# Prompt attention scores: ALiBi bias and causal mask accumulated in PSUM by a diagonal matmul, softmax read straight from PSUM, compact quad selector

A Trainium2 kernel in raw Bass, reviewed for correctness before it was run.

## The reference

~~~python
import math
import jax, jax.numpy as jnp
from jax import lax
import numpy as np
D_MODEL = 1024
BATCH = 1
SEQ = 256
DEPTH = 1
DEC_BATCH = 8
DEC_SEQ = 1
PAST_LEN = 2048
PAGE_SIZE = 128
N_HEADS = 8
HEAD_DIM = 64
ATTN_WIDTH = N_HEADS * HEAD_DIM
CONV_CH = D_MODEL // 2
CONV_WIDTH = 31
MOBA_BLOCK = 256
MOBA_TOPK = 3
Q_CHUNK = 16
D_FF = ((8 * D_MODEL // 3 + 255) // 256) * 256
EPS = 1e-6
NEG = -1e30
kernel_name = 'moba_conformer_hybrid_step'
def rms_norm(x, g):
    xf = x.astype(jnp.float32)
    y = xf * lax.rsqrt(jnp.mean(xf * xf, axis=-1, keepdims=True) + EPS)
    return (y * g.astype(jnp.float32)).astype(x.dtype)
def layer_norm(x, g, b):
    xf = x.astype(jnp.float32)
    mu = jnp.mean(xf, axis=-1, keepdims=True)
    var = jnp.mean(jnp.square(xf - mu), axis=-1, keepdims=True)
    y = (xf - mu) * lax.rsqrt(var + EPS)
    return (y * g.astype(jnp.float32) + b.astype(jnp.float32)).astype(x.dtype)
def alibi_slopes():
    return jnp.exp2(-8.0 * jnp.arange(1, N_HEADS + 1, dtype=jnp.float32) / N_HEADS)
def moba_attention(q, k, v, q_offset, slopes):
    B, Sq, H, Dh = q.shape
    T = k.shape[1]
    nb = -(-T // MOBA_BLOCK)
    pad = nb * MOBA_BLOCK - T
    kp = jnp.pad(k, ((0, 0), (0, pad), (0, 0), (0, 0)))
    vp = jnp.pad(v, ((0, 0), (0, pad), (0, 0), (0, 0)))
    kb = kp.reshape(B, nb, MOBA_BLOCK, H, Dh)
    vb = vp.reshape(B, nb, MOBA_BLOCK, H, Dh)
    k_mean = jnp.mean(kb.astype(jnp.float32), axis=2)
    t_q = q_offset + jnp.arange(Sq, dtype=jnp.int32)
    q_blk = t_q // MOBA_BLOCK
    gate = jnp.einsum('bshd,bnhd->bhsn', q.astype(jnp.float32), k_mean)
    fully_past = jnp.arange(nb, dtype=jnp.int32)[None, :] < q_blk[:, None]
    gate = jnp.where(fully_past[None, None], gate, NEG)
    ks = min(MOBA_TOPK, nb)
    _, idx = lax.top_k(gate, ks)
    qc = math.gcd(Q_CHUNK, Sq)
    nc = Sq // qc
    bi = jnp.arange(B)[:, None, None, None]
    hi = jnp.arange(H)[None, :, None, None]
    scale = Dh ** -0.5
    j_pos = jnp.arange(MOBA_BLOCK, dtype=jnp.int32)
    def chunk(ci):
        s0 = ci * qc
        q_c = lax.dynamic_slice_in_dim(q, s0, qc, axis=1).astype(jnp.float32) * scale
        idx_c = lax.dynamic_slice_in_dim(idx, s0, qc, axis=2)
        t_c = q_offset + s0 + jnp.arange(qc, dtype=jnp.int32)
        blk_c = t_c // MOBA_BLOCK
        k_sel = kb[bi, idx_c, :, hi].astype(jnp.float32)
        v_sel = vb[bi, idx_c, :, hi].astype(jnp.float32)
        s_sel = jnp.einsum('bqhd,bhqnjd->bhqnj', q_c, k_sel)
        pos_sel = idx_c[..., None] * MOBA_BLOCK + j_pos
        ok_sel = idx_c[..., None] < blk_c[None, None, :, None, None]
        dist_sel = (t_c[None, None, :, None, None] - pos_sel).astype(jnp.float32)
        s_sel = jnp.where(ok_sel, s_sel - slopes[None, :, None, None, None] * dist_sel, NEG)
        own0 = ((q_offset + s0) // MOBA_BLOCK) * MOBA_BLOCK
        k_own = lax.dynamic_slice_in_dim(kp, own0, MOBA_BLOCK, axis=1).astype(jnp.float32)
        v_own = lax.dynamic_slice_in_dim(vp, own0, MOBA_BLOCK, axis=1).astype(jnp.float32)
        s_own = jnp.einsum('bqhd,bjhd->bhqj', q_c, k_own)
        dist_own = (t_c[:, None] - (own0 + j_pos)[None, :]).astype(jnp.float32)
        s_own = jnp.where(dist_own[None, None] >= 0.0,
                          s_own - slopes[None, :, None, None] * dist_own[None, None], NEG)
        scores = jnp.concatenate([s_sel.reshape(B, H, qc, ks * MOBA_BLOCK), s_own], axis=-1)
        p = jax.nn.softmax(scores, axis=-1)
        p_sel = p[..., :ks * MOBA_BLOCK].reshape(B, H, qc, ks, MOBA_BLOCK)
        p_own = p[..., ks * MOBA_BLOCK:]
        o = (jnp.einsum('bhqnj,bhqnjd->bqhd', p_sel, v_sel)
             + jnp.einsum('bhqj,bjhd->bqhd', p_own, v_own))
        return o.astype(q.dtype)
    out = lax.map(chunk, jnp.arange(nc, dtype=jnp.int32))
    return out.transpose(1, 0, 2, 3, 4).reshape(B, Sq, H * Dh)
def depthwise_causal_conv(buf, w):
    return lax.conv_general_dilated(buf, w, window_strides=(1,), padding='VALID',
                                    dimension_numbers=('NWC', 'WIO', 'NWC'),
                                    feature_group_count=CONV_CH)
def hybrid_layer(x, c, k_past, v_past, conv_past, pos0, w_ada, b_ada, g_norm1, w_in, g_q, g_k,
                 w_attn_proj, w_dwconv, b_dwconv, g_conv_ln, b_conv_ln, w_conv_proj, w_out,
                 g_norm2, w_ffn_in, w_ffn_out):
    B, S, _ = x.shape
    mod = jax.nn.silu(c) @ w_ada + b_ada
    sh1, sc1, gt1, sh2, sc2, gt2 = [m[:, None, :] for m in jnp.split(mod, 6, axis=-1)]
    h = rms_norm(x, g_norm1) * (1.0 + sc1) + sh1
    proj = h @ w_in
    A, C, D = ATTN_WIDTH, CONV_CH, D_MODEL
    q, k, v, glu_a, glu_b, gate_a, gate_c = jnp.split(
        proj, [A, 2 * A, 3 * A, 3 * A + C, 3 * A + 2 * C, 3 * A + 2 * C + D], axis=-1)
    q = rms_norm(q.reshape(B, S, N_HEADS, HEAD_DIM), g_q)
    k = rms_norm(k.reshape(B, S, N_HEADS, HEAD_DIM), g_k)
    v = v.reshape(B, S, N_HEADS, HEAD_DIM)
    k_all = jnp.concatenate([k_past, k], axis=1)
    v_all = jnp.concatenate([v_past, v], axis=1)
    attn = moba_attention(q, k_all, v_all, pos0, alibi_slopes()) @ w_attn_proj
    u = glu_a * jax.nn.sigmoid(glu_b)
    conv_in = jnp.concatenate([conv_past, u], axis=1)
    cv = depthwise_causal_conv(conv_in, w_dwconv) + b_dwconv
    cv = jax.nn.silu(layer_norm(cv, g_conv_ln, b_conv_ln)) @ w_conv_proj
    mix = (jax.nn.sigmoid(gate_a) * attn + jax.nn.sigmoid(gate_c) * cv) @ w_out
    x = x + gt1 * mix
    h2 = rms_norm(x, g_norm2) * (1.0 + sc2) + sh2
    f_g, f_u = jnp.split(h2 @ w_ffn_in, 2, axis=-1)
    x = x + gt2 * ((jax.nn.silu(f_g) * f_u) @ w_ffn_out)
    return x, k, v, conv_in[:, -(CONV_WIDTH - 1):]
def setup_inputs(seed: int = 0) -> dict:
    key = jax.random.key(seed)
    ks = jax.random.split(key, 24)
    f32 = jnp.float32
    n_pages = PAST_LEN // PAGE_SIZE
    n_used = DEC_BATCH * n_pages
    n_phys = n_used + max(1, n_used // 4)
    nrm = lambda k, shape, s: jax.random.normal(k, shape, f32) * s
    page_table = jax.random.permutation(ks[0], n_phys)[:n_used].reshape(DEC_BATCH, n_pages).astype(jnp.int32)
    w_in_cols = 3 * ATTN_WIDTH + 2 * CONV_CH + 2 * D_MODEL
    return {
        'x_prompt': nrm(ks[1], (BATCH, SEQ, D_MODEL), 1.0),
        'x_sample': nrm(ks[2], (DEC_BATCH, DEC_SEQ, D_MODEL), 1.0),
        'cache_k': nrm(ks[3], (n_phys, PAGE_SIZE, N_HEADS, HEAD_DIM), 1.0),
        'cache_v': nrm(ks[4], (n_phys, PAGE_SIZE, N_HEADS, HEAD_DIM), 1.0),
        'state_conv': nrm(ks[5], (DEC_BATCH, CONV_WIDTH - 1, CONV_CH), 0.5),
        'page_table': page_table,
        'c_prompt': nrm(ks[6], (BATCH, D_MODEL), 1.0),
        'c_sample': nrm(ks[7], (DEC_BATCH, D_MODEL), 1.0),
        'w_ada': nrm(ks[8], (D_MODEL, 6 * D_MODEL), 0.5 * D_MODEL ** -0.5),
        'b_ada': nrm(ks[9], (6 * D_MODEL,), 0.01),
        'g_norm1': 1.0 + nrm(ks[10], (D_MODEL,), 0.02),
        'w_in': nrm(ks[11], (D_MODEL, w_in_cols), D_MODEL ** -0.5),
        'g_q': 1.0 + nrm(ks[12], (HEAD_DIM,), 0.02),
        'g_k': 1.0 + nrm(ks[13], (HEAD_DIM,), 0.02),
        'w_attn_proj': nrm(ks[14], (ATTN_WIDTH, D_MODEL), ATTN_WIDTH ** -0.5),
        'w_dwconv': nrm(ks[15], (CONV_WIDTH, 1, CONV_CH), CONV_WIDTH ** -0.5),
        'b_dwconv': nrm(ks[16], (CONV_CH,), 0.01),
        'g_conv_ln': 1.0 + nrm(ks[17], (CONV_CH,), 0.02),
        'b_conv_ln': nrm(ks[18], (CONV_CH,), 0.01),
        'w_conv_proj': nrm(ks[19], (CONV_CH, D_MODEL), CONV_CH ** -0.5),
        'w_out': nrm(ks[20], (D_MODEL, D_MODEL), D_MODEL ** -0.5),
        'g_norm2': 1.0 + nrm(ks[21], (D_MODEL,), 0.02),
        'w_ffn_in': nrm(ks[22], (D_MODEL, 2 * D_FF), D_MODEL ** -0.5),
        'w_ffn_out': nrm(ks[23], (D_FF, D_MODEL), D_FF ** -0.5),
    }
def reference(x_prompt, x_sample, cache_k, cache_v, state_conv, page_table, c_prompt, c_sample,
              w_ada, b_ada, g_norm1, w_in, g_q, g_k, w_attn_proj, w_dwconv, b_dwconv,
              g_conv_ln, b_conv_ln, w_conv_proj, w_out, g_norm2, w_ffn_in, w_ffn_out):
    weights = (w_ada, b_ada, g_norm1, w_in, g_q, g_k, w_attn_proj, w_dwconv, b_dwconv,
               g_conv_ln, b_conv_ln, w_conv_proj, w_out, g_norm2, w_ffn_in, w_ffn_out)
    B = x_prompt.shape[0]
    DB = x_sample.shape[0]
    k_past0 = jnp.zeros((B, 0, N_HEADS, HEAD_DIM), x_prompt.dtype)
    v_past0 = jnp.zeros((B, 0, N_HEADS, HEAD_DIM), x_prompt.dtype)
    conv0 = jnp.zeros((B, CONV_WIDTH - 1, CONV_CH), x_prompt.dtype)
    y_prompt = x_prompt
    for _ in range(DEPTH):
        y_prompt, k_prompt, v_prompt, conv_prompt = hybrid_layer(
            y_prompt, c_prompt, k_past0, v_past0, conv0, 0, *weights)
    k_past = cache_k[page_table].reshape(DB, -1, N_HEADS, HEAD_DIM)
    v_past = cache_v[page_table].reshape(DB, -1, N_HEADS, HEAD_DIM)
    y_sample = x_sample
    for _ in range(DEPTH):
        y_sample, k_sample, v_sample, conv_sample = hybrid_layer(
            y_sample, c_sample, k_past, v_past, state_conv, PAST_LEN, *weights)
    return (y_prompt, y_sample, k_prompt, v_prompt, conv_prompt, k_sample, v_sample, conv_sample)
_drawn_inputs = setup_inputs
def setup_inputs(seed=0):
    import zlib
    import numpy as np
    out = dict(_drawn_inputs(seed))
    spreads = {}
    factors = {'b_ada': 2.866,
     'g_norm1': 2.821,
     'g_q': 18.507,
     'g_k': 7.813,
     'b_dwconv': 8.0,
     'g_conv_ln': 23.495,
     'b_conv_ln': 48.583,
     'g_norm2': 8.0}
    for name, (base, spread) in spreads.items():
        noise = np.random.default_rng([zlib.crc32(name.encode()), seed]).standard_normal(out[name].shape)
        drawn = base * np.exp(spread * noise) if base else spread * noise
        out[name] = __import__('jax').numpy.asarray(drawn.astype(out[name].dtype))
    for name, factor in factors.items():
        out[name] = (out[name] * factor).astype(out[name].dtype)
    return out
~~~

## The kernel before

This version passed the check below.

Parts that the change does not touch are left out, as marked.

~~~python
from contextlib import ExitStack
import concourse.bass as bass
from concourse import mybir
F32 = mybir.dt.float32
F32R = mybir.dt.float32r
I32 = mybir.dt.int32
U32 = mybir.dt.uint32
ALU = mybir.AluOpType
ACT = mybir.ActivationFunctionType
AX = mybir.AxisListType
P = 128
D = 1024
KD = D // P
S = 256
B = 8
R = S + B
H, DH = 8, 64
A = H * DH
AT = A // P
C = 512
CT = C // P
TAPS = 31
DFF = 2816
FT = DFF // P
PG = 16
CH = 2
PC = PG // CH
QU = 4
STEPS = 4
PER_STEP = PG // STEPS
NB = 8
TOPK = 3
PAST = PG * P
NPHYS = 160
EPS = 1e-6
NEG = -1e30
FAR = 1e33
SLOT = 4096
RING = 3
K_RING = 3
V_ADA, V_G1, V_G2, V_BDW, V_GLN, V_BLN, V_GQ, V_GK, V_ROWS = 0, 48, 56, 64, 68, 72, 76, 77, 78
THIRD = {0: "a2", 1: "b2", 2: "a3", 3: "b3", 4: "g10", 5: "g13"}
FIRST_GATE = (0, 2, 4, 6, 8, 11, 14)
SLOTS = (["ada0", "ada1", "ada2", "ada3", "q", "k", "v", "glu"] + [f"mix{n}" for n in range(B - 1)]
# ... lines 45 to 47 left out
UNITS = ([(f"{name}{t}", slot, t, 0, 4) for name, slot in (("cp", "conv"), ("ap", "attn")) for t in range(8)]
# ... lines 49 to 51 left out
UNIT_RING = 4
AHEAD = UNIT_RING - 1
FIRST_OUT, FIRST_FFN = 2 * KD, 3 * KD
LAST_UNIT = {slot: u for u, (_, slot, _, _, _) in enumerate(UNITS)}
ADA_AFTER = {3: 4, 9: 5, 13: 6, FIRST_OUT + 1: 7, FIRST_OUT + 3: 8, FIRST_OUT + 5: 9}
ADT_AFTER = {5: 4, 11: 5, 15: 6, FIRST_OUT + 2: 7, FIRST_OUT + 4: 8, FIRST_OUT + 6: 9, FIRST_FFN + 5: 10, FIRST_FFN + 9: 11}
TOGETHER = 3
PLACE = dict(zip(SLOTS, [0, 1, 2, 0, 1, 2, 0, 1] + [n % 2 for n in range(B - 1)]))
PLACE.update(conv=2, attn=1, mod4=0, mod5=0, out0=3, mod6=2, out1=4, mod7=0, mod8=2, mod9=0, mod10=3, mod11=4)
PLACE.update({name: (1, 2, 0)[n % 3] for n, name in enumerate(x for x in SLOTS if x[0] == "f")})
BEFORE = {name: next((x for x in reversed(SLOTS[:n]) if PLACE[x] == PLACE[name]), None) for n, name in enumerate(SLOTS)}
LOADS = {name: sum(1 for x in SLOTS[:n + 1] if PLACE[x] == PLACE[name]) for n, name in enumerate(SLOTS)}
FILLS = (["c"] + [f"x{t}" for t in range(8)] + ["vec", "st0", "st1", "adt"]
# ... lines 65 to 83 left out
NUMBER = {name: n for n, name in enumerate(FILLS)}
SPLITS = ([("q", t, f"q{t}") for t in range(1, 4)] + [(x, t, f"{x}{t}") for x in "kv" for t in range(4)]
          + [("glu", 0, "a0"), ("glu", 2, "b0"), ("glu", 1, "a1"), ("glu", 3, "b1")])
SPLIT = {name: n for n, (_, _, name) in enumerate(SPLITS)}
ON_POOL = tuple(name for _, _, name in SPLITS if name != "q2")
ON_DVE = tuple(name for _, _, name in SPLITS if name not in ON_POOL)
PRE_RING = 4
H_BY_DVE = 5
LAST_FILL = {"q": "q3", "k": "k3", "v": "v3", "glu": "b1"}
# ... lines 93 to 95 left out
CONV_RING = 4
CONV_LOOPS = 6
CONV_PART = CT * (TAPS - 1) // CONV_LOOPS
CONV_SPLIT = (6, 6, 8)
def program(nc, x_prompt, x_sample, cache_k, cache_v, state_conv, page_table, c_prompt, c_sample,
# ... lines 101 to 103 left out
    with ExitStack() as ctx:
        def sb(name, shape, dt=F32):
            return ctx.enter_context(nc.sbuf_tensor(name, shape, dt))
        def sb_early(name, shape, dt=F32):
            return early.enter_context(nc.sbuf_tensor(name, shape, dt))
        def pb(name):
            return ctx.enter_context(nc.psum_tensor(name, [P, 512], F32))
        def sem(name):
            return ctx.enter_context(nc.semaphore(name))
        twin = ExitStack()
        wrest = twin.enter_context(nc.sbuf_tensor("wrest", [P, RING, SLOT], F32R))
# ... lines 115 to 120 left out
        prT = sb("prT", [P, 384])
        qsplit = sb("qsplit", [P, A], F32R)
        qsel = sb("qsel", [P, B], F32R)
        ident = sb("ident", [P, P])
        ones = sb("ones", [P, P])
        halves = sb("halves", [P, P])
        quad = sb("quad", [P, QU])
        pageof = sb("pageof", [P, PC])
        stepof = sb("stepof", [P, CH, H])
        inquad = sb("inquad", [P, QU, P], F32R)
        distm = sb("distm", [P, 384])
        slopes = sb("slopes", [P, H])
        dists = sb("dists", [P, PG])
        posal = sb("posal", [2, 2, P], F32R)
        lower = sb("lower", [P, NB, NB])
        vt = sb("vt", [P, V_ROWS + TAPS * CT])
        vec = vt[:, 0:V_ROWS]
        taps = vt[:, V_ROWS:].rearrange("p (t c) -> p t c", c=CT)
        modT = sb("modT", [P, 48, B + 1])
        cT = sb("cT", [P, KD, 32])
# ... lines 141 to 166 left out
        before_loop.enter_context(nc.sbuf_tensor("under1", [P, 15 * 1024], F32))
        phi = before_loop.enter_context(nc.sbuf_tensor("phi", [P, PRE_RING, KD, P], F32R))
        before_loop.enter_context(nc.sbuf_tensor("under2", [P, 12 * R + 2 * A + CT * (TAPS - 1 + R) + 8], F32))
        hsplit = before_loop.enter_context(nc.sbuf_tensor("hsplit", [P, 2 * KD, R], F32R))
# ... lines 171 to 185 left out
        middle.enter_context(nc.sbuf_tensor("splits", [P, 2 * UNIT_RING * 8 * P + 2 * CT * R + 2 * KD * R + 2 * AT * R], F32))
        more = middle.enter_context(nc.sbuf_tensor("more", [P, 2, SLOT], F32))
# ... lines 188 to 254 left out
        rows_by_dve = sem("rows_by_dve")
        sq_ready, sq_used = sem("sq_ready"), sem("sq_used")
        qsq_ready, qsq_summed, qroot_ready, qsn_ready = sem("qsq_ready"), sem("qsq_summed"), sem("qroot_ready"), sem("qsn_ready")
        qs_turned, qlo_ready = sem("qs_turned"), sem("qlo_ready")
        head_root, head_inv, norm_spread, norm_read = sem("head_root"), sem("head_inv"), sem("norm_spread"), sem("norm_read")
        so_ready, u_ready = sem("so_ready"), sem("u_ready")
        hhi_ready, hlo_ready, phi_ready = sem("hhi_ready"), sem("hlo_ready"), sem("phi_ready")
        rest_by_pool, rest_by_dve = sem("rest_by_pool"), sem("rest_by_dve")
        qs_ready, qbc_ready = sem("qs_ready"), sem("qbc_ready")
        scored = sem("scored")
        gs_ready, gst_ready, gate_ready = sem("gs_ready"), sem("gst_ready"), sem("gate_ready")
        pen_ready, mask_ready, prin_ready, chain_zero = sem("pen_ready"), sem("mask_ready"), sem("prin_ready"), sem("chain_zero")
        m1_ready, m1t_ready, dg_ready, mb_ready = sem("m1_ready"), sem("m1t_ready"), sem("dg_ready"), sem("mb_ready")
        s2_ready, e_ready, es_ready, tot_ready = sem("s2_ready"), sem("e_ready"), sem("es_ready"), sem("tot_ready")
        own_ready, ownrow_ready, ownt_ready = sem("own_ready"), sem("ownrow_ready"), sem("ownt_ready")
        p_ready, pvm_ready, pv_ready, o_ready = sem("p_ready"), sem("pvm_ready"), sem("pv_ready"), sem("o_ready")
        ps_ready, pb_ready, pe_ready, pn_ready = sem("ps_ready"), sem("pb_ready"), sem("pe_ready"), sem("pn_ready")
        pt_ready, pc_ready, po_ready, pp_ready = sem("pt_ready"), sem("pc_ready"), sem("po_ready"), sem("pp_ready")
        ln_c, ln_s, cv_ready = sem("ln_c"), sem("ln_s"), sem("cv_ready")
# ... lines 274 to 320 left out
        def _(sp):
            def load(name):
                dst = slot_at(name)
                before = BEFORE[name]
                if name == "conv":
                    sp.wait_ge(k_used, STEPS // CH * (CH * B - 1))
                if name == "mod4":
                    sp.wait_ge(v_full[CH - 1], 16 * B)
                if name == "out0":
                    sp.wait_ge(v_used, CH * B)
                if name == "out1":
                    sp.wait_ge(pp_ready, B)
# ... lines 333 to 341 left out
                kind, num = name.rstrip("0123456789"), int(name[len(name.rstrip("0123456789")):] or 0)
                def cols(w, c0, n_):
                    return w[:, c0:c0 + n_].rearrange("(k p) n -> p k n", p=P)
                glu0 = 3 * A
# ... lines 346 to 392 left out
        def _(pool):
# ... lines 394 to 400 left out
            g.affine_select(out=ident[:, :], in_=ident[:, :], compare_op=ALU.not_equal, fill=1.0,
                            base=0, pattern=[[-1, P]], channel_multiplier=1).then_inc(consts, 1)
            pool.wait_ge(consts, 1)
            step(g.memset(ones[:, :], 1.0))
# ... lines 405 to 411 left out
            g.iota(lanes[:, :], pattern=[[0, PC], [1, P // PC]], base=0, channel_multiplier=0,
                   allow_small_or_imprecise_dtypes=True).then_inc(lanes_ready, 1)
            pool.wait_ge(lanes_ready, 1)
            for r0, a, n in ((V_ADA, b_ada, 48), (V_G1, g_norm1, 8), (V_G2, g_norm2, 8), (V_BDW, b_dwconv, 4),
                             (V_GLN, g_conv_ln, 4), (V_BLN, b_conv_ln, 4)):
                pool.dma_start(vecn[r0:r0 + n, :], a.rearrange("(t p) -> t p", p=P)).then_inc(vec_in, 16)
            for r0, a in ((V_GQ, g_q), (V_GK, g_k)):
                for e in range(2):
                    pool.dma_start(vecn[r0:r0 + 1, DH * e:DH * e + DH], a.rearrange("(o d) -> o d", o=1))\
                        .then_inc(vec_in, 16)
            pool.dma_start(tapn, w_dwconv.rearrange("t o (c p) -> (t o c) p", p=P)).then_inc(vec_in, 16)
            for t in range(2):
                pool.dma_start(stn[:, t, :], state_conv[4 * t:4 * t + 4].rearrange("b t c -> (b t) c")).then_inc(st_in, 16)
            step(g.iota(distm[:, 0:P], pattern=[[-1, P]], base=0, channel_multiplier=1,
                        allow_small_or_imprecise_dtypes=True))
            step(g.iota(distm[:, P:384], pattern=[[-1, 2 * P]], base=P, channel_multiplier=1,
                        allow_small_or_imprecise_dtypes=True))
            step(g.affine_select(out=distm[:, 0:P], in_=distm[:, 0:P], compare_op=ALU.is_ge, fill=FAR,
                                 base=0, pattern=[[-1, P]], channel_multiplier=1))
            step(g.affine_select(out=distm[:, P:384], in_=distm[:, P:384], compare_op=ALU.is_ge, fill=FAR,
                                 base=P, pattern=[[-1, 2 * P]], channel_multiplier=1))
            for h in range(H):
                step(g.memset(slopes[:, h:h + 1], -2.0 ** (-8.0 * (h + 1) / H)))
            two = slice(0, 2)
            step(g.iota(dists[two, :].rearrange("p (c j) -> p c j", c=CH), pattern=[[-PC * P, CH], [-1, PC]], base=PAST,
                        channel_multiplier=0, allow_small_or_imprecise_dtypes=True))
            step(g.affine_select(out=dists[two, :], in_=dists[two, :], compare_op=ALU.not_equal, fill=-float(PC),
                                 base=-1, pattern=[[0, PG]], channel_multiplier=1))
            step(g.iota(spots[two, :], pattern=[[1, P]], base=0, channel_multiplier=0,
                        allow_small_or_imprecise_dtypes=True))
            step(g.affine_select(out=spots[two, :], in_=spots[two, :], compare_op=ALU.not_equal, fill=1.0,
                                 base=0, pattern=[[0, P]], channel_multiplier=1))
            step(g.memset(lower[:, :, :], 1.0))
            step(g.affine_select(out=lower[:, :, :], in_=lower[:, :, :], compare_op=ALU.is_gt, fill=0.0,
                                 base=0, pattern=[[1, NB], [-1, NB]], channel_multiplier=0))
            step(g.memset(inquad[:, :, :].bitcast(F32), 0.0))
            for q in range(QU):
                step(g.memset(inquad[0:H, q, 32 * q:32 * q + 32].bitcast(F32), 1.0))
            step(g.tensor_copy(posal[:, 0, :], spots[two, :]))
            step(g.tensor_tensor(posal[:, 1, :].rearrange("p (g h) -> p g h", h=H),
                                 dists[two, :].unsqueeze(2).to_broadcast([2, PG, H]),
                                 slopes[two, :].unsqueeze(1).to_broadcast([2, PG, H]), ALU.mult))
            step(g.memset(qsel[:, :].bitcast(F32), 0.0))
            step(g.tensor_copy(qsel[0:B, :], ident[0:B, 0:B]))
            step(g.tensor_copy(qsel[32:32 + B, :], ident[32:32 + B, 32:32 + B]))
            step(g.memset(qsplit[:, :].bitcast(F32), 0.0))
            step(g.memset(headof[:, :], 0.0))
# ... lines 459 to 473 left out
            def gather_k(chunk):
                if chunk < CH * B:
                    if chunk >= K_RING:
                        pool.wait_ge(k_used, STEPS // CH * (chunk - K_RING + 1))
                    gather(k_place[chunk % K_RING], cache_k, k_full[chunk % K_RING], chunk // CH, chunk % CH)
            def gather_v(b, c):
                if b >= 1:
                    pool.wait_ge(v_used, CH * (b - 1) + c + 1)
                gather(vring[:, PC * c:PC * c + PC, :], cache_v, v_full[c], b, c)
            def add_taps(b, part):
# ... lines 484 to 525 left out
        def _(act):
# ... lines 527 to 546 left out
            act.wait_ge(row_sq, 3)
            func(rowfac, rowsq, ACT.Sqrt, scale=1.0 / D, bias=eps[:, :]).then_inc(row_root, 1)
            def root(name, n, dst):
                bank = when_full(act, name)
# ... lines 551 to 555 left out
            for m in range(2):
                func(firstrows[:, P * m:P * m + P], modbank[m][:, 0:P], ACT.Copy).then_inc(rows_of_mod, 1)
            def raw(name, t):
                bank = when_full(act, f"{name}{t}")
                freed(func(qkvT[:, "qkv".index(name) * 4 + t, :], bank[:, 0:R], ACT.Copy), f"{name}{t}")
            def square(name, t):
                n_sq = "qk".index(name) * 4 + t
                wait_freed(act, f"{name}{t}")
                if n_sq >= 4:
                    act.wait_ge(sq_used, n_sq - 3)
                func(tmp2[:, n_sq % 4, :], qkvT[:, n_sq, :], ACT.Square).then_inc(sq_ready, 1)
            def high(name):
                slot, _, _ = SPLITS[SPLIT[name]]
                w, _, part = split_tile(name)
                act.wait_ge(w_full[PLACE[slot]], 32 * LOADS[slot])
                if SPLIT[name] >= PRE_RING:
                    act.wait_ge(acc_full, NUMBER[SPLITS[SPLIT[name] - PRE_RING][2]] + 1)
                func(part, w, ACT.Copy).then_inc(phi_ready, 1)
            act.wait_ge(gs1_ready, 1)
            for t in range(H_BY_DVE, KD):
                func(hT[:, t, 0:S], hT[:, t, 0:S], ACT.Identity, scale=gs[:, t, 0:1], bias=modT[:, t, 0:1])\
                    .then_inc(h_by_act, 1)
            high("q1")
            for t in range(KD):
                act.wait_ge(h_ready, min(t + 1, H_BY_DVE))
                if t >= H_BY_DVE:
                    act.wait_ge(h_by_act, t - H_BY_DVE + 1)
                func(hhi[:, t, :], hT[:, t, :], ACT.Copy).then_inc(hhi_ready, 1)
            high("q2")
            raw("q", 0)
# ... lines 586 to 594 left out
            wait_freed(act, "q3")
            func(qsq, qT[:, :, S:R], ACT.Square).then_inc(qsq_ready, 1)
            act.wait_ge(qsq_summed, 1)
            func(qroot, chain[:, 0:32].rearrange("p (t b) -> p t b", t=4), ACT.Sqrt, scale=1.0 / DH, bias=eps[:, :])\
# ... lines 599 to 604 left out
            act.wait_ge(consts, 3)
            func(qsplit[32:32 + B, :], psS[32:32 + B, :], ACT.Copy).then_inc(qs_ready, 1)
            func(qsplit[0:B, :], psS[0:B, :], ACT.Copy).then_inc(qs_ready, 1)
            func(snat, psS[0:B, :].rearrange("p (a n) -> p a n", a=2), ACT.Copy).then_inc(qs_ready, 1)
            square("k", 0)
            raw("k", 1)
# ... lines 611 to 619 left out
            act.wait_ge(sq_used, 8)
            func(headsums, small[0:2 * H, 0:R], ACT.Sqrt, scale=1.0 / DH, bias=eps[0:2 * H, :]).then_inc(head_root, 1)
            high("v2")
            raw("v", 1)
# ... lines 624 to 671 left out
            def split_weights(u):
                if u < len(UNITS):
                    w, place, n, full = unit(u)
                    act.wait_ge(*full)
                    unit_place_free(act, u)
                    func(whi[:, place, 0:n, :], w, ACT.Copy).then_inc(whi_ready, 1)
            def conv_rows():
                act.wait_ge(ln_s, 1)
                for t in range(CT):
                    func(cvT[:, t, :], cvT[:, t, :], ACT.Silu, scale=vec[:, V_GLN + t:V_GLN + t + 1],
                         bias=vec[:, V_BLN + t:V_BLN + t + 1]).then_inc(cv_ready, 1)
                act.wait_ge(stored, 16 * 9)
                for t in range(CT):
                    act.wait_ge(cv_ready, t + 1)
                    func(chi[:, t, :], cvT[:, t, :], ACT.Copy).then_inc(rhi_ready, 1)
            def values(b):
                act.wait_ge(v_used, CH * (b + 1))
                func(pvm[:, :], pv[:, :], ACT.Copy).then_inc(pvm_ready, 1)
                if b == B - 1:
                    split_weights(AHEAD)
                    split_weights(AHEAD + 1)
                act.wait_ge(pv_ready, b + 1)
                for e in range(2):
                    rows = slice(DH * e, DH * e + DH)
                    func(oT[rows, :, S + b], pvT[rows, e:H:2], ACT.Copy).then_inc(o_ready, 1)
            for b in range(B):
                i, j = b // 2, b % 2
                if b == B - 1:
                    act.wait_ge(k_used, STEPS * B)
                    for n in range(AHEAD):
                        split_weights(n)
                tap_products(b, 0)
                if b >= 1:
                    values(b - 1)
                else:
                    glu("a", 1)
                act.wait_ge(pb_ready, b + 1)
                for t, (c0, c1) in enumerate(((0, P), (P, 384))):
                    func(pr[:, c0:c1], pr[:, c0:c1], ACT.Exp, bias=pmx[:, t:t + 1],
                         accum_out=psum_[:, t:t + 1]).then_inc(pe_ready, 1)
                if b == 0:
                    glu("b", 1)
                elif b <= 4:
                    glu("ab"[1 - j], (b - 1) // 2 + 2)
                elif b - 1 in THIRD:
                    gate(int(THIRD[b - 1][1:]))
                tap_products(b, 1)
                act.wait_ge(prin_ready, b + 1)
                for t, (c0, c1) in enumerate(((0, P), (P, 384))):
                    func(pr[:, c0:c1], pr[:, c0:c1], ACT.Copy, scale=prin[:, t:t + 1]).then_inc(pn_ready, 1)
                if b < B - 1:
                    gate(FIRST_GATE[b])
                act.wait_ge(s2_ready, b + 1)
                func(s1[:, :, :], s1[:, :, :], ACT.Exp).then_inc(e_ready, 1)
                act.wait_ge(pt_ready, b + 1)
                act.wait_ge(pp_ready, b)
                func(prT[:, :], psT[:, 0:384], ACT.Copy).then_inc(pc_ready, 1)
                tap_products(b, 2)
                if b == B - 2:
# ... lines 731 to 740 left out
                act.wait_ge(pp_ready, b + 1)
                func(oT[DH * j:DH * j + DH, i, 0:S], psO[DH * j:DH * j + DH, 0:S], ACT.Copy).then_inc(po_ready, 1)
                if b < B - 1:
                    gate(FIRST_GATE[b] + 1)
# ... lines 745 to 747 left out
            def split_row(t, ready):
                act.wait_ge(ready, t + 1)
                func(xhi[:, t, :], hT[:, t, :], ACT.Copy).then_inc(xhi_ready, 1)
            for n_unit, (name, _, _, _, k1) in enumerate(UNITS):
                if n_unit >= 2:
# ... lines 753 to 755 left out
                if n_unit == 5:
                    act.wait_ge(ownt_ready, 2)
                    act.wait_ge(po_ready, B)
                    for t in range(AT):
                        func(ahi[:, t, :], oT[:, t, :], ACT.Copy).then_inc(rhi_ready, 1)
                if name[:2] == "ap" and name != "ap0":
                    split_row(int(name[2:]) - 1, mix_ready)
                if name == "ap7":
                    split_row(KD - 1, mix_ready)
                if name == f"o{KD - 1}":
                    func(es[:, 0:1], eps[:, :], ACT.Sqrt)
                    act.wait_ge(ss2_ready, 1)
                    func(rstd, chain[:, 0:R], ACT.Sqrt, scale=1.0 / D, bias=eps[:, :]).then_inc(root2_ready, 1)
                    mod_rows(10)
                    for t in range(KD):
# ... lines 771 to 773 left out
                        func(hT[:, t, 0:S], hT[:, t, 0:S], ACT.Identity, scale=gs[:, t, 0:1],
                             bias=modT[:, 24 + t, 0:1]).then_inc(h2_ready, 1)
                        split_row(t, h2_ready)
                if name[0] == "f" and int(name[1:]) % 2 == 0:
# ... lines 778 to 789 left out
        def _(dve):
            v = nc.vector
            steps = [0]
            def mark(ins):
                steps[0] += 1
                ins.then_inc(dve_step, 1)
                return steps[0]
            def step(ins):
                dve.wait_ge(dve_step, mark(ins))
            dve.wait_ge(pt_in, 16)
            dve.wait_ge(lanes_ready, 1)
            dve.wait_ge(consts, 1)
            at_lanes = mark(v.tensor_tensor(lanes[:, :], lanes[:, :], ident[:, :], ALU.mult))
            at_sel = mark(v.tensor_reduce(pageof[:, :], ident[:, :].rearrange("p (q r) -> p q r", q=PC), AX.X, ALU.add))
            dve.wait_ge(dve_step, at_lanes)
            at_lane = mark(v.tensor_reduce(lane[:, :], lanes[:, :], AX.X, ALU.add))
            dve.wait_ge(dve_step, at_sel)
            step(v.tensor_tensor(pagesel, ptable[:, :].rearrange("p (b c q) -> p b c q", b=B, q=PC),
                                 pageof[:, :].unsqueeze(1).unsqueeze(1).to_broadcast([P, B, CH, PC]), ALU.mult))
            step(v.tensor_reduce(pagesum, pagesel, AX.X, ALU.add))
            dve.wait_ge(dve_step, at_lane)
            v.tensor_scalar(rowof[:, :, :], pagesum, float(P // PC), lane[:, :], ALU.mult, ALU.add).then_inc(rows_ready, 1)
            v.tensor_reduce(quad[:, :], ident[:, :].rearrange("p (e r) -> p e r", e=QU), AX.X, ALU.add).then_inc(sel_ready, 1)
            v.tensor_reduce(stepof[:, :, :], ident[:, :].rearrange("p (c j h) -> p c h j", c=CH, h=H), AX.X, ALU.add)\
                .then_inc(sel_ready, 1)
# ... lines 815 to 875 left out
            step(v.reciprocal(qroot, qroot))
            v.scalar_tensor_tensor(qsn, qT[:, :, S:R], vec[:, V_GQ:V_GQ + 1], qroot, ALU.mult, ALU.mult).then_inc(qsn_ready, 1)
            dve.wait_ge(qs_ready, 1)
            v.tensor_tensor(qsplit[32:32 + B, :], psS[32:32 + B, :], qsplit[32:32 + B, :].bitcast(F32),
# ... lines 880 to 921 left out
            def own_scores():
# ... lines 923 to 925 left out
                v.tensor_tensor(soq[:, 1, :].rearrange("p (b h) -> p b h", b=B),
                                soq[:, 0, 0:H].unsqueeze(1).to_broadcast([B, B, H]),
                                ident[0:B, 0:B].unsqueeze(2).to_broadcast([B, B, H]), ALU.mult).then_inc(so_ready, 1)
            def gated_glu(t):
                wait_freed(dve, f"a{t}")
# ... lines 931 to 961 left out
            for b in range(B):
# ... lines 963 to 972 left out
                    multiply_next(0)
                dve.wait_ge(gs_ready, b + 1)
                v.tensor_copy(gsT[:, :], sums_).then_inc(gst_ready, 1)
                if b == 0:
                    own_scores()
                    dve.wait_ge(consts, 3)
                    gated_glu(0)
                    dve.wait_ge(u_ready, 1)
                add_up_next(0)
                dve.wait_ge(ps_ready, b + 1)
                dve.wait_ge(pt_ready, b)
                at_pr = mark(v.scalar_tensor_tensor(pr[:, :], distm[:, :], slopes[:, b:b + 1], psS[:, 0:384],
                                                    ALU.mult, ALU.add))
                dve.wait_ge(gate_ready, b + 1)
                at_gate = mark(v.tensor_copy(gate[:, :], gate_))
                dve.wait_ge(dve_step, at_pr)
                mark(v.tensor_reduce(pmx[:, 0:1], pr[:, 0:P], AX.X, ALU.max, negate=True))
                dve.wait_ge(dve_step, at_gate)
                at_less = mark(v.tensor_tensor(cmp1[:, :, :], gm, gn, ALU.subtract))
                v.tensor_reduce(pmx[:, 1:2], pr[:, P:384], AX.X, ALU.max, negate=True).then_inc(pb_ready, 1)
                dve.wait_ge(dve_step, at_less)
                at_first = mark(v.scalar_tensor_tensor(cmp2[:, :, :], cmp1[:, :, :], 0.0, lower[0:H, :, :],
                                                       ALU.is_equal, ALU.mult))
                if b == 0:
                    wait_freed(dve, "so")
                mark(v.tensor_copy(s1[:, PG, :], sown[:, b, :]))
                dve.wait_ge(dve_step, at_first)
                at_count = mark(v.scalar_tensor_tensor(cmp2[:, :, :], cmp1[:, :, :], 0.0, cmp2[:, :, :],
                                                       ALU.is_gt, ALU.add))
                dve.wait_ge(dve_step, at_count)
                at_rank = mark(v.tensor_reduce(gate[:, :], cmp2[:, :, :], AX.X, ALU.add))
                dve.wait_ge(dve_step, at_rank)
                v.scalar_tensor_tensor(pen[:, :, :], gate[:, :].unsqueeze(2).to_broadcast([H, NB, H]), float(TOPK),
                                       bars[:, :].unsqueeze(1).to_broadcast([H, NB, H]), ALU.is_ge, ALU.mult)\
# ... lines 1007 to 1012 left out
                at_s1 = mark(v.tensor_tensor(s1[:, 0:PG, :].rearrange("p g h -> p (g h)"),
                                             sall[:, j, :, :].rearrange("p g h -> p (g h)"), mask_, ALU.add))
                dve.wait_ge(dve_step, at_s1)
                v.tensor_reduce(m1, s1[:, :, :].rearrange("p g h -> p h g"), AX.X, ALU.max).then_inc(m1_ready, 1)
                add_up_next(1)
                if j == 0 and 0 < i < CT - 1:
                    gated_glu(i + 1)
                dve.wait_ge(pe_ready, 2 * b + 2)
                v.reciprocal(prin, psum_).then_inc(prin_ready, 1)
                dve.wait_ge(m1t_ready, b + 1)
                at_nmx = mark(v.tensor_reduce(nmx, turned_, AX.X, ALU.max, negate=True))
                dve.wait_ge(dve_step, at_nmx)
                v.tensor_scalar(dg, ident[0:H, 0:H], nmx, None, ALU.mult).then_inc(dg_ready, 1)
                multiply_next(2)
                if b == B - 1:
# ... lines 1028 to 1036 left out
                dve.wait_ge(e_ready, b + 1)
                v.tensor_reduce(es, s1[:, 0:PG, :].rearrange("p g h -> p h g"), AX.X, ALU.add).then_inc(es_ready, 1)
                if b == B - 1:
                    split_weights(1)
# ... lines 1041 to 1044 left out
                at_tot = mark(v.tensor_tensor(rinv, spread_sum, s1[:, PG, :], ALU.add))
                dve.wait_ge(dve_step, at_tot)
                at_rinv = mark(v.reciprocal(rinv, rinv))
                dve.wait_ge(dve_step, at_rinv)
                dve.wait_ge(v_used, CH * b)
                v.tensor_tensor(pg[:, :, :], s1[:, 0:PG, :], rinv.unsqueeze(1).to_broadcast([P, PG, H]),
                                ALU.mult).then_inc(p_ready, 1)
# ... lines 1052 to 1083 left out
            dve.wait_ge(rlo_ready, CT + AT)
            def split_row(t, base):
                dve.wait_ge(xhi_ready, base + t + 1)
                v.tensor_tensor(xlo[:, t, :], hT[:, t, :], xhi[:, t, :].bitcast(F32), ALU.subtract)\
                    .then_inc(xlo_ready, 1)
# ... lines 1089 to 1154 left out
        def _(pe):
# ... lines 1156 to 1186 left out
            def mod_turned(n):
                wait_freed(pe, f"ada{n}")
                bank = bank_for(f"adt{n}")
                nc.tensor.transpose(bank[:, 0:P], mrow[:, n % 2, :], ident[:, :]).then_inc(acc_full, 1)
            def first_modulation(n):
                w = slot_ready(f"ada{n}", 2)
# ... lines 1193 to 1202 left out
            for t in range(KD):
                bank = bank_for(f"x{t}")
                for r in range(2):
                    nc.tensor.transpose(bank[:, P * r:P * r + P], xn[:, r, P * t:P * t + P], ident[:, :])
                nc.tensor.transpose(bank[:, S:R], xn[0:B, 2, P * t:P * t + P], ident[0:B, 0:B]).then_inc(acc_full, 1)
            pe.wait_ge(consts, 2)
            pe.wait_ge(row_diag, 3)
# ... lines 1210 to 1215 left out
            nc.tensor.transpose(bank[:, 0:V_ROWS], vecn, ident[0:V_ROWS, 0:V_ROWS])
            nc.tensor.transpose(bank[:, V_ROWS:V_ROWS + TAPS * CT], tapn, ident[0:TAPS * CT, 0:TAPS * CT]).then_inc(acc_full, 1)
            pe.wait_ge(st_in, 32)
            for e in range(2):
# ... lines 1220 to 1246 left out
            def split(name, k0=0, k1=KD):
# ... lines 1248 to 1257 left out
                if k1 == KD:
                    ins.then_inc(acc_full, 1)
            def to_rows(name, src, c0, n):
                bank = bank_for(name)
                for t in range(4):
                    ins = nc.tensor.transpose(bank[0:n, P * t:P * t + P], src[:, t, c0:c0 + n], ident[:, :])
                ins.then_inc(acc_full, 1)
            def spread_query(b):
                if b >= 2:
                    pe.wait_ge(scored, STEPS * (b - 1))
                mm(qbc[b % 2][:, :], qsel[0:32 + B, b:b + 1].to_broadcast([32 + B, P]), qsplit[0:32 + B, :],
                   start=True, stop=True)\
                    .then_inc(qbc_ready, 1)
            def prompt_scores(h):
                rws, t = slice(DH * (h % 2), DH * (h % 2) + DH), h // 2
                pe.wait_ge(pb_ready, h)
                mm(psS[:, 0:P], qT[rws, t, 0:P], kT[rws, t, 0:P], start=True, stop=True)
                mm(psS[:, P:384], qT[rws, t, P:S], kT[rws, t, 0:S], start=True, stop=True).then_inc(ps_ready, 1)
            def head_sums(n):
                pe.wait_ge(sq_ready, n + 1)
                mm(small[0:2 * H, 0:R], wsel[:, 14 - 2 * n:30 - 2 * n], tmp2[:, n % 4, :], start=n == 0, stop=n == 7)\
                    .then_inc(sq_used, 1)
            def spread_norm(n):
                bank = normbank[n]
                pe.wait_ge(head_inv, 1)
                if n == 0:
                    pe.wait_ge(qs_ready, 3)
# ... lines 1285 to 1300 left out
            pe.wait_ge(qsq_ready, 1)
            mm(chain[:, 0:32], halves[:, :], qsq.rearrange("p t b -> p (t b)"), start=True, stop=True).then_inc(qsq_summed, 1)
            split("k0", k0=2, k1=6)
            pe.wait_ge(qsn_ready, 1)
# ... lines 1305 to 1381 left out
            for b in range(B):
# ... lines 1383 to 1395 left out
                if b == 0:
                    pe.wait_ge(so_ready, 1)
                    bank = bank_for("so")
                    mm(bank[:, 0:B * H], ones[0:B, :], soq[:, 1, :], start=True, stop=True).then_inc(acc_full, 1)
                if b + 2 < B:
                    spread_query(b + 2)
                if b >= 1:
                    turn_values(b - 1)
                else:
                    split("a1")
                if b - 1 in THIRD:
                    tile(THIRD[b - 1], mix, 2, hT, k0=4, k1=7)
                pe.wait_ge(pen_ready, b + 1)
                blocks = pen[:, :, :].rearrange("p (c e) h -> p e c h", e=QU)
                mm(mask_, posal[:, 0, :], posal[:, 1, :], start=True, stop=False)
                for e in range(QU):
                    ins = mm(mask_.rearrange("p (c j h) -> p c j h", c=CH, h=H), inquad[0:H, e, :],
                             blocks[:, e].unsqueeze(2).to_broadcast([H, CH, PC, H]), start=False, stop=e == QU - 1)
                ins.then_inc(mask_ready, 1)
                if b - 1 in THIRD:
                    tile(THIRD[b - 1], mix, 2, hT, k0=7)
                if b == 0:
                    split("b1")
                pe.wait_ge(m1_ready, b + 1)
                nc.tensor.transpose(turned_, m1, ident[:, :]).then_inc(m1t_ready, 1)
                if b < B - 1:
                    mix, first = slot_ready(f"mix{b}"), FIRST_GATE[b]
                    tile(f"g{first}", mix, 0, hT, k1=4)
                pe.wait_ge(dg_ready, b + 1)
                mm(spread_max, ones[0:H, :], dg, start=True, stop=True).then_inc(mb_ready, 1)
                if b < B - 1:
                    tile(f"g{first}", mix, 0, hT, k0=4)
# ... lines 1428 to 1430 left out
                for t in range(3):
                    ins = nc.tensor.transpose(psT[:, P * t:P * t + P], pr[:, P * t:P * t + P], ident[:, :])
                ins.then_inc(pt_ready, 1)
                if b == B - 2:
                    to_rows("ct", u, S, TAPS - 1 + B)
# ... lines 1436 to 1439 left out
                pe.wait_ge(es_ready, b + 1)
                mm(spread_sum, ones[:, :], es, start=True, stop=True).then_inc(tot_ready, 1)
                rws, vcols = slice(DH * j, DH * j + DH), slice(DH * b, DH * b + DH)
                pe.wait_ge(pc_ready, b + 1)
                mm(psO[rws, 0:S], vnat[:, 0, vcols], prT[:, 0:S], start=True, stop=False)
                mm(psO[rws, P:S], vnat[:, 1, vcols], prT[:, S:384], start=False, stop=True).then_inc(pp_ready, 1)
                if b < B - 1:
                    tile(f"g{first + 1}", mix, 1, hT, k0=5)
# ... lines 1448 to 1454 left out
            def square_sum():
                pe.wait_ge(x2_sq, KD - 1)
                mm(chain[:, 0:R], ones[:, :], sq[:, 0, :], start=True, stop=True).then_inc(ss2_ready, 1)
            weigh_values(B - 1)
            conv_unit(0)
# ... lines 1460 to 1502 left out
INS = ["x_prompt", "x_sample", "cache_k", "cache_v", "state_conv", "page_table", "c_prompt", "c_sample",
       "w_ada", "b_ada", "g_norm1", "w_in", "g_q", "g_k", "w_attn_proj", "w_dwconv", "b_dwconv",
       "g_conv_ln", "b_conv_ln", "w_conv_proj", "w_out", "g_norm2", "w_ffn_in", "w_ffn_out"]
OUTS = [("y_prompt", (1, S, D)), ("y_sample", (B, 1, D)), ("k_prompt", (1, S, H, DH)), ("v_prompt", (1, S, H, DH)),
        ("conv_prompt", (1, TAPS - 1, C)), ("k_sample", (B, 1, H, DH)), ("v_sample", (B, 1, H, DH)),
        ("conv_sample", (B, TAPS - 1, C))]
def kernel(**inputs):
# ... lines 1510 to 1514 left out
    for name in INS:
        a = np.ascontiguousarray(inputs[name])
        arrays[f"in_{name}"] = a
        args[name] = nc.dram_tensor(f"in_{name}", a.shape, mybir.dt.from_np(a.dtype), kind="ExternalInput").ap()
    for name, shape in OUTS:
        args[name] = nc.dram_tensor(f"out_{name}", shape, F32, kind="ExternalOutput").ap()
# ... lines 1521 to 1524 left out
~~~

## The change

The change takes the ALiBi and causal-mask addition off the Vector engine. PE first multiplies a slope diagonal by the distance matrix into `psS`, then accumulates the query-key products on top. DVE takes row maxima directly from `psS`, and ACT's exponential reads `psS` and writes `pr`, so the separate [128, 384] add disappears. ACT rebuilds the diagonal for each head, and the four-plane `inquad` selector becomes one sliding window in `onequad`.

~~~diff
--- before.py
+++ after.py
@@ -126,10 +126,11 @@
         halves = sb("halves", [P, P])
         quad = sb("quad", [P, QU])
         pageof = sb("pageof", [P, PC])
         stepof = sb("stepof", [P, CH, H])
-        inquad = sb("inquad", [P, QU, P], F32R)
-        distm = sb("distm", [P, 384])
+        onequad = sb("onequad", [P, 3 * 32 + P], F32R)
+        distm = sb("distm", [P, 384], F32R)
+        slopediag = sb("slopediag", [P, P], F32R)
         slopes = sb("slopes", [P, H])
         dists = sb("dists", [P, PG])
         posal = sb("posal", [2, 2, P], F32R)
         lower = sb("lower", [P, NB, NB])
@@ -260,8 +261,9 @@
         so_ready, u_ready = sem("so_ready"), sem("u_ready")
         hhi_ready, hlo_ready, phi_ready = sem("hhi_ready"), sem("hlo_ready"), sem("phi_ready")
         rest_by_pool, rest_by_dve = sem("rest_by_pool"), sem("rest_by_dve")
         qs_ready, qbc_ready = sem("qs_ready"), sem("qbc_ready")
+        diag_ready = sem("diag_ready")
         scored = sem("scored")
         gs_ready, gst_ready, gate_ready = sem("gs_ready"), sem("gst_ready"), sem("gate_ready")
         pen_ready, mask_ready, prin_ready, chain_zero = sem("pen_ready"), sem("mask_ready"), sem("prin_ready"), sem("chain_zero")
         m1_ready, m1t_ready, dg_ready, mb_ready = sem("m1_ready"), sem("m1t_ready"), sem("dg_ready"), sem("mb_ready")
@@ -421,16 +423,18 @@
                         .then_inc(vec_in, 16)
             pool.dma_start(tapn, w_dwconv.rearrange("t o (c p) -> (t o c) p", p=P)).then_inc(vec_in, 16)
             for t in range(2):
                 pool.dma_start(stn[:, t, :], state_conv[4 * t:4 * t + 4].rearrange("b t c -> (b t) c")).then_inc(st_in, 16)
-            step(g.iota(distm[:, 0:P], pattern=[[-1, P]], base=0, channel_multiplier=1,
+            dist = qkvT[:, 0:2, :].rearrange("p t r -> p (t r)")[:, 0:384]
+            step(g.iota(dist[:, 0:P], pattern=[[-1, P]], base=0, channel_multiplier=1,
                         allow_small_or_imprecise_dtypes=True))
-            step(g.iota(distm[:, P:384], pattern=[[-1, 2 * P]], base=P, channel_multiplier=1,
+            step(g.iota(dist[:, P:384], pattern=[[-1, 2 * P]], base=P, channel_multiplier=1,
                         allow_small_or_imprecise_dtypes=True))
-            step(g.affine_select(out=distm[:, 0:P], in_=distm[:, 0:P], compare_op=ALU.is_ge, fill=FAR,
+            step(g.affine_select(out=dist[:, 0:P], in_=dist[:, 0:P], compare_op=ALU.is_ge, fill=FAR,
                                  base=0, pattern=[[-1, P]], channel_multiplier=1))
-            step(g.affine_select(out=distm[:, P:384], in_=distm[:, P:384], compare_op=ALU.is_ge, fill=FAR,
+            step(g.affine_select(out=dist[:, P:384], in_=dist[:, P:384], compare_op=ALU.is_ge, fill=FAR,
                                  base=P, pattern=[[-1, 2 * P]], channel_multiplier=1))
+            step(g.tensor_copy(distm[:, :], dist))
             for h in range(H):
                 step(g.memset(slopes[:, h:h + 1], -2.0 ** (-8.0 * (h + 1) / H)))
             two = slice(0, 2)
             step(g.iota(dists[two, :].rearrange("p (c j) -> p c j", c=CH), pattern=[[-PC * P, CH], [-1, PC]], base=PAST,
@@ -443,11 +447,10 @@
                                  base=0, pattern=[[0, P]], channel_multiplier=1))
             step(g.memset(lower[:, :, :], 1.0))
             step(g.affine_select(out=lower[:, :, :], in_=lower[:, :, :], compare_op=ALU.is_gt, fill=0.0,
                                  base=0, pattern=[[1, NB], [-1, NB]], channel_multiplier=0))
-            step(g.memset(inquad[:, :, :].bitcast(F32), 0.0))
-            for q in range(QU):
-                step(g.memset(inquad[0:H, q, 32 * q:32 * q + 32].bitcast(F32), 1.0))
+            step(g.memset(onequad[:, :].bitcast(F32), 0.0))
+            step(g.memset(onequad[0:H, 3 * 32:4 * 32].bitcast(F32), 1.0))
             step(g.tensor_copy(posal[:, 0, :], spots[two, :]))
             step(g.tensor_tensor(posal[:, 1, :].rearrange("p (g h) -> p g h", h=H),
                                  dists[two, :].unsqueeze(2).to_broadcast([2, PG, H]),
                                  slopes[two, :].unsqueeze(1).to_broadcast([2, PG, H]), ALU.mult))
@@ -570,8 +573,9 @@
                 act.wait_ge(w_full[PLACE[slot]], 32 * LOADS[slot])
                 if SPLIT[name] >= PRE_RING:
                     act.wait_ge(acc_full, NUMBER[SPLITS[SPLIT[name] - PRE_RING][2]] + 1)
                 func(part, w, ACT.Copy).then_inc(phi_ready, 1)
+            func(slopediag[:, :], ident[:, :], ACT.Copy, scale=-2.0 ** (-8.0 / H)).then_inc(diag_ready, 1)
             act.wait_ge(gs1_ready, 1)
             for t in range(H_BY_DVE, KD):
                 func(hT[:, t, 0:S], hT[:, t, 0:S], ACT.Identity, scale=gs[:, t, 0:1], bias=modT[:, t, 0:1])\
                     .then_inc(h_by_act, 1)
@@ -693,8 +697,12 @@
                 act.wait_ge(pv_ready, b + 1)
                 for e in range(2):
                     rows = slice(DH * e, DH * e + DH)
                     func(oT[rows, :, S + b], pvT[rows, e:H:2], ACT.Copy).then_inc(o_ready, 1)
+            def slope_diagonal(h):
+                if h >= 1:
+                    act.wait_ge(ps_ready, h)
+                func(slopediag[:, :], ident[:, :], ACT.Copy, scale=-2.0 ** (-8.0 * (h + 1) / H)).then_inc(diag_ready, 1)
             for b in range(B):
                 i, j = b // 2, b % 2
                 if b == B - 1:
                     act.wait_ge(k_used, STEPS * B)
@@ -705,11 +713,14 @@
                     values(b - 1)
                 else:
                     glu("a", 1)
                 act.wait_ge(pb_ready, b + 1)
+                act.wait_ge(pt_ready, b)
                 for t, (c0, c1) in enumerate(((0, P), (P, 384))):
-                    func(pr[:, c0:c1], pr[:, c0:c1], ACT.Exp, bias=pmx[:, t:t + 1],
+                    func(pr[:, c0:c1], psS[:, c0:c1], ACT.Exp, bias=pmx[:, t:t + 1],
                          accum_out=psum_[:, t:t + 1]).then_inc(pe_ready, 1)
+                if b + 1 < B:
+                    slope_diagonal(b + 1)
                 if b == 0:
                     glu("b", 1)
                 elif b <= 4:
                     glu("ab"[1 - j], (b - 1) // 2 + 2)
@@ -978,19 +989,15 @@
                     dve.wait_ge(consts, 3)
                     gated_glu(0)
                     dve.wait_ge(u_ready, 1)
                 add_up_next(0)
-                dve.wait_ge(ps_ready, b + 1)
-                dve.wait_ge(pt_ready, b)
-                at_pr = mark(v.scalar_tensor_tensor(pr[:, :], distm[:, :], slopes[:, b:b + 1], psS[:, 0:384],
-                                                    ALU.mult, ALU.add))
                 dve.wait_ge(gate_ready, b + 1)
                 at_gate = mark(v.tensor_copy(gate[:, :], gate_))
-                dve.wait_ge(dve_step, at_pr)
-                mark(v.tensor_reduce(pmx[:, 0:1], pr[:, 0:P], AX.X, ALU.max, negate=True))
+                dve.wait_ge(ps_ready, b + 1)
+                mark(v.tensor_reduce(pmx[:, 0:1], psS[:, 0:P], AX.X, ALU.max, negate=True))
                 dve.wait_ge(dve_step, at_gate)
                 at_less = mark(v.tensor_tensor(cmp1[:, :, :], gm, gn, ALU.subtract))
-                v.tensor_reduce(pmx[:, 1:2], pr[:, P:384], AX.X, ALU.max, negate=True).then_inc(pb_ready, 1)
+                v.tensor_reduce(pmx[:, 1:2], psS[:, P:384], AX.X, ALU.max, negate=True).then_inc(pb_ready, 1)
                 dve.wait_ge(dve_step, at_less)
                 at_first = mark(v.scalar_tensor_tensor(cmp2[:, :, :], cmp1[:, :, :], 0.0, lower[0:H, :, :],
                                                        ALU.is_equal, ALU.mult))
                 if b == 0:
@@ -1269,11 +1276,13 @@
                    start=True, stop=True)\
                     .then_inc(qbc_ready, 1)
             def prompt_scores(h):
                 rws, t = slice(DH * (h % 2), DH * (h % 2) + DH), h // 2
-                pe.wait_ge(pb_ready, h)
-                mm(psS[:, 0:P], qT[rws, t, 0:P], kT[rws, t, 0:P], start=True, stop=True)
-                mm(psS[:, P:384], qT[rws, t, P:S], kT[rws, t, 0:S], start=True, stop=True).then_inc(ps_ready, 1)
+                pe.wait_ge(pe_ready, 2 * h)
+                pe.wait_ge(diag_ready, h + 1)
+                mm(psS[:, 0:384], slopediag[:, :], distm[:, :], start=True, stop=False)
+                mm(psS[:, 0:P], qT[rws, t, 0:P], kT[rws, t, 0:P], start=False, stop=False)
+                mm(psS[:, P:384], qT[rws, t, P:S], kT[rws, t, 0:S], start=False, stop=True).then_inc(ps_ready, 1)
             def head_sums(n):
                 pe.wait_ge(sq_ready, n + 1)
                 mm(small[0:2 * H, 0:R], wsel[:, 14 - 2 * n:30 - 2 * n], tmp2[:, n % 4, :], start=n == 0, stop=n == 7)\
                     .then_inc(sq_used, 1)
@@ -1408,9 +1417,9 @@
                 pe.wait_ge(pen_ready, b + 1)
                 blocks = pen[:, :, :].rearrange("p (c e) h -> p e c h", e=QU)
                 mm(mask_, posal[:, 0, :], posal[:, 1, :], start=True, stop=False)
                 for e in range(QU):
-                    ins = mm(mask_.rearrange("p (c j h) -> p c j h", c=CH, h=H), inquad[0:H, e, :],
+                    ins = mm(mask_.rearrange("p (c j h) -> p c j h", c=CH, h=H), onequad[0:H, 32 * (3 - e):32 * (3 - e) + P],
                              blocks[:, e].unsqueeze(2).to_broadcast([H, CH, PC, H]), start=False, stop=e == QU - 1)
                 ins.then_inc(mask_ready, 1)
                 if b - 1 in THIRD:
                     tile(THIRD[b - 1], mix, 2, hT, k0=7)
~~~

## The check

The check is the build for the chip, then a run in the instruction-level simulator with its race detector on. The run must end, and the outputs must be finite and agree with the reference within bounds. The ways it can end:

A. it passes
B. a data race: two accesses to the same memory (SBUF, PSUM or DRAM) that nothing orders, a PSUM bank conflict among them
C. a semaphore race: a wait that different increments can meet, or an increment or clear that is not ordered with a wait and can change what the wait sees
D. deadlock or hang: instructions wait on each other for ever, whether the build finds the cycle, the simulator stops, or the run times out
E. NaN or inf turns up in an output or on the way
F. wrong values: finite, but they differ from the reference by more than the check allows
G. a read of memory that was never written or still holds another tile's data, or an access out of bounds
H. the build refuses the kernel: no space, an operand or instruction that the hardware rules do not allow, or a check of the builder such as low-precision accumulation
I. the chip stops the program with an error

## The review, before the run

**Arithmetic.** `slopediag.T @ distm` gives slope × distance. The slopes are −2^-(h+1), and the unmasked distances are integers up to 255, so the products are exact. Masked entries are finite: 1e33 × 2^-8 is about 4e30, and the diagonal's zeros times 1e33 are 0. Safe.

**Accumulation group.** The first matmul has `start=True` over columns 0:384 and all 128 partitions. The two score matmuls follow directly on PE with `start=False`, and their column ranges split 0:384. The PSUM page says a first matmul clears the bank's written bits, and nothing comes between these three. Columns 0:P end on `stop=False`, but `psO` already does the same. Safe.

**psS reuse.** DVE reads it before `pb_ready`, and ACT reads it after `act.wait_ge(pb_ready, b + 1)`. PE overwrites it only after `pe.wait_ge(pe_ready, 2 * h)`, with two increments per head. Safe, unless a hidden view such as `mask_` lives in columns 384:512 of that bank. ACT's read would then meet PE's write after `pen_ready`.

**pr, pmx, prin.** `act.wait_ge(pt_ready, b)` replaces DVE's wait before `pr` is overwritten. `pmx` is protected because `ps_ready` b+1 follows `pe_ready` 2b. `prin` is rewritten only after `pe_ready` 2b+2, behind ACT's earlier copies. Safe.

**slopediag.** There is one early write plus seven in the loop, so `diag_ready` reaches 8, and head h waits for h+1. Each rewrite waits `ps_ready` ≥ h, the last matmul of head h−1. That count was already met before `pb_ready`, so it adds no cycle. The early read of `ident` follows PE results that themselves needed `ident`. Safe.

**Deadlock.** In trip b, ACT issues the next diagonal right after its exponentials and before the normalising copies. Score calls at the start of a trip, or after the `pr` transposes, can proceed. The call site is not shown.

**distm on PE.** `spread_norm(0)` waits `qs_ready` 3, and ACT produced those after `act.wait_ge(consts, 3)`. That wait also guards the `qsplit` memset, which Pool issues after `distm`. Ordered.

**onequad.** The ones lie in columns 96:128 and the window starts at 32(3−e), so they appear at 32e:32e+32. The last window ends at 224, the tensor's width. Safe. SBUF use falls by 160 floats per partition: 512 become 224 + 128.

**Dtypes.** Both diagonal-matmul operands are F32R and are written as F32R by a Pool copy and an ACT copy, as `posal` and `hhi` already are. The memset through `bitcast(F32)` was accepted before.

**Least trusted place: the scratch.** `dist = qkvT[:, 0:2, :]...[:, 0:384]` is written by Pool's iota and affine_select steps and read by `step(g.tensor_copy(distm[:, :], dist))`. ACT's `raw("q", 0)` then writes columns 0:264 of the same bytes, and `raw("q", 1)` writes 264:528.

`step` orders Pool only against itself. `raw("q", 0)` waits for the q0 bank to fill. That depends on the weights, on h from DVE and ACT, and on PE's earlier fills. PE's visible Pool waits before it are `consts` 2 and the vec and state DMAs. Those DMAs are issued before `dist`, and `consts` 2 is probably raised with `ones`, also before it.

ACT's `act.wait_ge(consts, 3)` would cover the scratch, but it stands after the q projection. q0 is absent from `SPLITS`, so Pool's weight remainders do not gate it either. Elapsed time keeps the accesses apart, but no visible semaphore does. The old code had no such overlap, because `distm` was built in place. A hidden dependency could still close this, such as Pool producing `row_diag` or `consts` 2 being raised late. Early tensors overlaid on `qkvT` would make it worse.

Chances: A 0.38, B 0.48, C 0.01, D 0.04, E 0.01, F 0.04, G 0.01, H 0.03, I 0.00.

Forecast: B

## The result

The version failed with a data race.

~~~text
RaceCondition: Single-core race (core 0)
WRITE(qkvT) without proper synchronization with prior op READ(qkvT) which is Pool instruction #33, but this WRITE is only synchronized with Pool instructions through #15.
Prior Instruction I-256 :  PL TensorCopy wait:S[pool_step]>=11 out=[dt.float32r@distm_set:[[384, 128], [1, 384]]] in=[dt.float32@qkvT_set:[[3168, 128], [1, 384]]]  update:S[pool_step]++1
Current Instruction I-898 : ACT Activation wait:S[acc_full]>=14 out=[dt.float32@qkvT_set:[[3168, 128], [1, 264]]] in=[dt.float32@acc1_set:[[512, 128], [1, 264]], 0, 1, 0] func=ActivationFunctionType.Copy  update:S[acc_free1]++1
~~~

## The repair

A later version passed the same check. Against the failing version:

~~~diff
--- before.py
+++ after.py
@@ -418,19 +418,19 @@
                              (V_GLN, g_conv_ln, 4), (V_BLN, b_conv_ln, 4)):
                 pool.dma_start(vecn[r0:r0 + n, :], a.rearrange("(t p) -> t p", p=P)).then_inc(vec_in, 16)
             for r0, a in ((V_GQ, g_q), (V_GK, g_k)):
                 for e in range(2):
                     pool.dma_start(vecn[r0:r0 + 1, DH * e:DH * e + DH], a.rearrange("(o d) -> o d", o=1))\
                         .then_inc(vec_in, 16)
             pool.dma_start(tapn, w_dwconv.rearrange("t o (c p) -> (t o c) p", p=P)).then_inc(vec_in, 16)
             for t in range(2):
                 pool.dma_start(stn[:, t, :], state_conv[4 * t:4 * t + 4].rearrange("b t c -> (b t) c")).then_inc(st_in, 16)
-            dist = qkvT[:, 0:2, :].rearrange("p t r -> p (t r)")[:, 0:384]
+            dist = vring[:, 0, 0:384]
             step(g.iota(dist[:, 0:P], pattern=[[-1, P]], base=0, channel_multiplier=1,
                         allow_small_or_imprecise_dtypes=True))
             step(g.iota(dist[:, P:384], pattern=[[-1, 2 * P]], base=P, channel_multiplier=1,
                         allow_small_or_imprecise_dtypes=True))
             step(g.affine_select(out=dist[:, 0:P], in_=dist[:, 0:P], compare_op=ALU.is_ge, fill=FAR,
                                  base=0, pattern=[[-1, P]], channel_multiplier=1))
             step(g.affine_select(out=dist[:, P:384], in_=dist[:, P:384], compare_op=ALU.is_ge, fill=FAR,
                                  base=P, pattern=[[-1, 2 * P]], channel_multiplier=1))
             step(g.tensor_copy(distm[:, :], dist))
~~~

## Why

**The fault.** The new bias matmul takes `distm` as an F32R operand. The change therefore builds the distances in a plain scratch and converts them with `step(g.tensor_copy(distm[:, :], dist))`. The scratch was placed in live storage: `dist = qkvT[:, 0:2, :].rearrange("p t r -> p (t r)")[:, 0:384]`. Each tile of `qkvT` holds R = 256 + 8 = 264 columns, so these 384 columns are all of tile 0 and the first 120 of tile 1. Tile 0 is where `raw("q", 0)` puts the first q projection.

**How the message arises.** The prior instruction is Pool's TensorCopy, reading 384 columns of `qkvT` and writing `distm`. The row pitch of 3168 equals 12 × 264, which fits the twelve q, k and v tiles. The current instruction is an ACT Copy of 264 columns from a PSUM bank into `qkvT`. It waits for `acc_full`, as `raw` does through `when_full`. The first such write in ACT's printed code is `raw("q", 0)`, and the message fits it, although the printed pattern gives no column offset.

That write waits only for its bank to fill. `step` makes Pool wait for Pool's own counter, and nothing in the printed code makes ACT or PE wait for that copy before the bank is filled. ACT's `act.wait_ge(consts, 3)` comes later in ACT's code.

The tool gives the gap in numbers: the copy is Pool #33, and the write is ordered only behind Pool #15. Counting back, four iota and affine_select steps come before the copy, and before them 6 + 4 + 1 + 2 = 13 DMA starts. If each takes one number and the waits take none, #15 is the `lanes` iota just before the DMAs. ACT's known history would then end before the whole `dist` block. That numbering is an inference.

The earlier kernel had no such hazard. It built the distances inside `distm`, which ACT never writes in the printed code.

**The repair.** Its only changed line is `dist = vring[:, 0, 0:384]`. The printed writer of `vring` is `gather_v`, whose DMAs Pool issues. In code order the copy and its `step` wait come before that function is even defined, so Pool cannot start a gather into `vring` before the copy has finished. Program order on one engine, with a completion wait, orders the reuse.

This cures the fault, since ACT's writes to `qkvT` and Pool's scratch no longer share bytes. The diagonal matmul, the PSUM-read softmax and the `onequad` window are untouched by the repair and passed the check with it.

**What is not settled.** The tool stopped at one pair. `raw("q", 1)` writes columns 264:528 and so overlaps the last 120 scratch columns; whether that pair would also be reported is not run. Keeping the scratch in `qkvT` and adding an ACT wait on a later Pool semaphore before `raw("q", 0)` should also order the pair; not run.

## On a chip

The fault is real in principle: the Trainium skill's page "Trainium Architecture — The Big Picture" says that engines run in parallel, synchronise only through semaphores, and that unsynchronised access to the same memory is a hazard. If ACT's q write fell between Pool's scratch writes and its copy, `distm` would take q values as distances, and if it came before Pool's scratch writes, q itself would be overwritten. No chip run is shown, and the tool lists the Pool read as the prior access, so the order may usually come out right by elapsed time.

## The review in hindsight

The forecast was right, and the review named the exact pair: Pool's `tensor_copy` from `dist` against ACT's `raw("q", 0)`. The deciding step was "`step` orders Pool only against itself", followed by listing the Pool waits that could reach ACT through PE and placing each before the `dist` block.

It also saw that `act.wait_ge(consts, 3)` would have covered the scratch but stands later in ACT's code. That kept a wait in the right queue from passing for protection.

It left `consts` 2 and `row_diag` open as possible hidden orderings, which was fair. The tool's figure, ordered through #15 against a copy at #33, settles that neither reached the copy. There is no real flaw in the argument.

## What to carry to other kernels

When a change borrows an existing buffer as setup scratch, list every later writer of those bytes on every engine, and find the semaphore that carries the last scratch read to each of them. A counter on which only its own engine waits does not by itself order another engine, and a wait placed after the conflicting write does not protect it. Where there is a choice, borrow storage whose next writer is issued by the same engine after a completion wait, as the passing version did.
